# A change to a kernel

A Trainium2 kernel in raw Bass. Each change is traced through the code before it is run; then its result is given, and at the end why.

## The inputs

From the reference program:

~~~python
D_MODEL = 1024
BATCH = 1
SEQ = 512
DEPTH = 2
CHUNK = 64
RMS_EPS = 1e-6
S5_WIDTH = 512
S5_GROUP_CH = 16
S5_GROUPS = S5_WIDTH // S5_GROUP_CH
S5_STATE = 64
ML_HEADS = 4
ML_HEAD_DIM = 128
ML_WIDTH = ML_HEADS * ML_HEAD_DIM
ML_CONV = 4
AB_IN = S5_WIDTH + 3 * ML_WIDTH
AB_OUT = S5_WIDTH + ML_WIDTH
SWA_Q_HEADS = 16
SWA_KV_HEADS = 2
SWA_GROUP = SWA_Q_HEADS // SWA_KV_HEADS
SWA_HEAD_DIM = 64
SWA_WINDOW = 128
SWA_WIN_CHUNKS = SWA_WINDOW // CHUNK
SWA_QKV = (SWA_Q_HEADS + 2 * SWA_KV_HEADS) * SWA_HEAD_DIM
N_REL_BUCKETS = 32
REL_MAX_DIST = 128
D_FF = 2816
FFN_CONV = 3
N_EVEN = (DEPTH + 1) // 2
N_ODD = DEPTH // 2
kernel_name = 'hybrid_s5_mlstm_swa_convffn'
~~~

The reference program's inputs, by name, type and shape:

~~~text
x: float32 [1, 512, 1024]
rel_bias: float32 [32, 16]
norm_mix_g: float32 [2, 1024]
norm_ffn_g: float32 [2, 1024]
norm_final_g: float32 [1024]
ffn_w_up: float32 [2, 1024, 5632]
ffn_conv_w: float32 [2, 3, 2816]
ffn_conv_b: float32 [2, 2816]
ffn_w_down: float32 [2, 2816, 1024]
ab_w_in: float32 [1, 1024, 2048]
s5_log_dt: float32 [1, 32]
s5_a_re: float32 [1, 32, 64]
s5_a_im: float32 [1, 32, 64]
s5_b_re: float32 [1, 32, 64, 16]
s5_b_im: float32 [1, 32, 64, 16]
s5_c_re: float32 [1, 32, 16, 64]
s5_c_im: float32 [1, 32, 16, 64]
s5_d: float32 [1, 512]
s5_w_glu: float32 [1, 512, 512]
ml_conv_w: float32 [1, 4, 512]
ml_conv_b: float32 [1, 512]
ml_w_q: float32 [1, 4, 128, 128]
ml_w_k: float32 [1, 4, 128, 128]
ml_w_gates: float32 [1, 1536, 8]
ml_b_gates: float32 [1, 8]
ml_norm_g: float32 [1, 512]
ab_w_out: float32 [1, 1024, 1024]
swa_w_qkv: float32 [1, 1024, 1280]
swa_b_qkv: float32 [1, 1280]
swa_sinks: float32 [1, 16]
swa_w_o: float32 [1, 1024, 1024]
~~~

## The kernel

This version passes the check below. Parts that the changes do not touch are left out, as marked.

~~~python
from contextlib import ExitStack
import numpy as np
import concourse.bass as bass
from concourse import mybir
P = 128
SEQ = 512
DM = 1024
KB = DM // P
D_FF = 2816
FJ = D_FF // P
HEADS = 4
SB = SEQ // P
GROUPS, GCH, STATE = 32, 16, 64
PAIRS = GROUPS // 2
CH = P // GCH
NCH = SEQ // CH
SUP = 8
QH, AHD, WIN = 16, 64, 64
NC = SEQ // WIN
KW = 2 * WIN + 1
EPS = 1e-6
DEN_SCALE = EPS * P / DM
NUM_BANK = (6, 0, 6, 6)
Y_AFTER = ((), (), (0, 1), (2, 3))
EXPM_LOG = 10
T_IN, T_QK = 0, 16
T_YB = 17
T_GLU = 19
T_YA = 21
T_OUT = 23
T_UP = [27, 113]
T_DN = [T_UP[0] + 2 * FJ, T_UP[1] + 2 * FJ]
T_QKV = T_DN[0] + 3 * KB
NQKV = 10
T_WO = T_QKV + NQKV
T_END = T_DN[1] + 3 * KB
assert T_WO + KB == T_UP[1] and T_END % 2 == 1
O_IN, O_QK, O_GLU, O_OUT = 0, 16, 24, 28
O_UP = [36, 106]
O_DN = [O_UP[0] + 2 * FJ, O_UP[1] + 2 * FJ]
O_QKV = O_DN[0] + KB
O_WO = O_QKV + NQKV
assert O_WO + KB == O_UP[1]
RAWS, RING = 2, 4
IN_BANKS = 7
COLS = {}
def _col(name, n):
    COLS[name] = (sum(w for _, w in COLS.values()), n)
for _n, _w in (("g_mix0", KB), ("g_ffn0", KB), ("g_mix1", KB), ("g_ffn1", KB), ("g_fin", KB),
               ("fw0", 4 * FJ), ("fw1", 4 * FJ), ("mlw", 4 * HEADS), ("mlb", HEADS), ("mlg", HEADS),
               ("bqkv", NQKV), ("sink", QH // 2), ("bgate", 1), ("ddiag", GROUPS),
               ("ldt", PAIRS), ("are", PAIRS), ("aim", PAIRS), ("wg", 12 * 8)):
    _col(_n, _w)
NCOL = sum(w for _, w in COLS.values())
OUT_TILES = [T_YA, T_YA, T_YA + 1, T_YA + 1] + [T_OUT + k for k in range(4)]
OUT_SPLITS = [None, T_YA + RING, None, T_YA + 1 + RING] + [T_OUT + k + RING for k in range(4)]
WO_TILES = [T_WO + m for m in range(KB)]
WO_SPLITS = [T_WO + m + RING for m in range(KB)]
def used_count(t):
    return t + 1 if t < T_QK else t if t < T_GLU else t - 2
class Steps:
    def __init__(self, sem):
        self.sem, self.n, self.i, self.per = sem, 0, None, 0
    def up(self, ins):
        ins.then_inc(self.sem, 1)
        self.n += 1
    def value(self):
        return self.n if self.i is None else self.i * self.per + self.n
    def enter(self, i, per):
        self.i, self.per, self.base = i, per, self.n
    def leave(self, iters):
        assert self.n - self.base == self.per, (self.n - self.base, self.per)
        self.i, self.n = None, self.base + self.per * iters
def build(nc, wstream, xT, params, bc, consts, band, outT, u_scratch, y_scratch):
    f32, f32r = mybir.dt.float32, mybir.dt.float32r
    ACT, ALU, AX = mybir.ActivationFunctionType, mybir.AluOpType, mybir.AxisListType
    ctx = ExitStack()
    def sem(name):
        return ctx.enter_context(nc.semaphore(name))
    top = [nc.sbuf_base + (-nc.sbuf_base) % 64]
    def at(name, shape, offset, dt=f32):
        return nc.alloc_sbuf_tensor_at(name, shape, dt, offset=offset)
    def size(shape):
        return (int(np.prod(shape[1:])) * 4 + 63) // 64 * 64
    def sb(name, shape, dt=f32):
        o = top[0]
        top[0] += size(shape)
        return at(name, shape, o, dt)
# ... lines 89 to 91 left out
    xn_at = top[0]
# ... lines 93 to 95 left out
    ident, tri = con[:, 0, :], con[:, 1, :]
# ... lines 97 to 103 left out
    prm = sb("prm", [P, NCOL + 1])
    def col(name, j=0, parts=P):
        o = COLS[name][0] + j
        return prm[0:parts, o:o + 1]
    def cols(name, parts=P):
        o, n = COLS[name]
        return prm[0:parts, o:o + n]
    base = top[0]
    end = nc.sbuf_usable_end
    def plan(*items, start=base):
        o, out = start, []
        for name, shape, dt in items:
            out.append(at(name, shape, o, dt))
            o += size(shape)
        assert o <= end, (items[0][0], o - end)
        return out
# ... lines 120 to 126 left out
    (fre, fim, gre, gim, m1re, m1im, uc, uperm, xchi, xclo, sigo, xs, ksb) = plan(
        ("fre", F2, f32), ("fim", F2, f32), ("gre", F2, f32), ("gim", F2, f32),
        ("m1re", F2, f32), ("m1im", F2, f32), ("uc", [P, GROUPS, NCH], f32), ("uperm", [P, 4, SEQ], f32),
        ("xchi", [P, 4, SEQ], f32r), ("xclo", [P, 4, SEQ], f32r), ("sigo", [P, 4, SEQ], f32),
        ("xs", [P, 2, PAIRS, NCH + 1], f32), ("ksb", [P, GCH, GROUPS], f32))
# ... lines 132 to 134 left out
    qT = at("qT", [P, HEADS, SEQ], base + 4 * size(F2))
    kT = at("kT", [P, HEADS, SEQ], base + 5 * size(F2))
    vT = at("vT", [P, HEADS, SEQ], base + 6 * size(F2) + 8192)
# ... lines 138 to 144 left out
    bcp, xpad, cacc, xcf, ptmp, sm = plan(
        ("bcp", [P, 4, PAIRS * GCH], f32), ("xpad", [P, 3 + SEQ], f32), ("cacc", [P, SEQ], f32),
        ("xcf", [P, SEQ], f32), ("ptmp", [P, 4, 256], f32), ("sm", [P, 40, PAIRS], f32), start=tail)
    s5x_at = tail + 4096 + 2112 + 4096 + 4096 + 2560
    q_re, q_im = plan(("q_re", [P, SUP, PAIRS], f32), ("q_im", [P, SUP, PAIRS], f32),
                      start=s5x_at)
    keep_at = s5x_at + 1024
    acol, = plan(("acol", [P, SB, HEADS], f32), start=keep_at)
    qk2, aj2 = plan(("qk2", [P, 2 * PAIRS, SUP], f32), ("aj2", [P, 2 * PAIRS, SUP], f32), start=ssum_at)
    st1 = at("st1", [P, 2 * PAIRS, SUP], xn_at)
    st2 = at("st2", [P, 2 * PAIRS, SUP], xn_at + 1024)
    cdiag = at("cdiag", [P, 2, PAIRS, 2, GCH], xn_at + 4 * 2048)
    XD = [P, 2, PAIRS // 2, 2, NCH]
    xdiag = [at("xdiag0", XD, base + 6 * size(F2) + 8192), at("xdiag1", XD, xn_at + 8 * 2048)]
    hsq = at("hsq", [P, SEQ], xn_at + 2048)
    dsq = at("dsq", [P, 2, SEQ], xn_at + 2 * 2048)
    g8 = at("g8", [8, SEQ], xn_at + 6 * 2048)
    lf = at("lf", [HEADS, SEQ], xn_at + 7 * 2048)
    fcum = at("fcum", [HEADS, SEQ], xn_at + 14 * 2048)
    arow = at("arow", [HEADS, SEQ], xn_at + 15 * 2048)
    nmrow = at("nmrow", [HEADS, 2, SEQ], ssum_at - 4096)
    (aq, akd, avT, vwin, bandsb, sbuf2, pbuf, ptb, obuf, st) = plan(
        ("aq", [P, 8, SEQ], f32), ("akd", [P, 2, WIN + SEQ], f32), ("avT", [P, WIN + SEQ], f32),
        ("vwin", [P, NC, P], f32), ("bandsb", [P, 8, P], f32), ("sbuf2", [P, 2, 4, KW], f32),
        ("pbuf", [P, 4, 4, KW], f32), ("ptb", [P, 2, SEQ], f32), ("obuf", [P, 8, SEQ], f32),
        ("st", [P, 4, 3, 4], f32))
    assert base + 16384 + 2 * 2304 + 2304 + 2 * 4096 + 8 * 4096 + 16384 <= h_at
    outb = at("outb", [P, KB, SEQ], base)
    bank = [ctx.enter_context(nc.psum_tensor(f"bank{b}", [P, SEQ], f32)) for b in range(8)]
# ... lines 174 to 194 left out
    k_ready, k_copied, k_final, toep_clear, toep_built = (sem(n) for n in (
        "k_ready", "k_copied", "k_final", "toep_clear", "toep_built"))
    m1_ready, m1_copied = sem("m1_ready"), sem("m1_copied")
    s5in_ready, s5in_copied, scan_done = sem("s5in_ready"), sem("s5in_copied"), sem("scan_done")
    qk_ready, gates_ready, gates_copied, fsel_ready = (sem(n) for n in (
        "qk_ready", "gates_ready", "gates_copied", "fsel_ready"))
# ... lines 201 to 203 left out
        "acol_ready", "acol_copied", "vtok_ready", "vtok_copied"))
    nmb_ready, emb_ready, e_done, sc_ready, w_done, w_used = (sem(n) for n in (
        "nmb_ready", "emb_ready", "e_done", "sc_ready", "w_done", "w_used"))
    hsq_done, dsq_done, num_gated, floor_done, hms_ready, hms_added, hfac_done, yb_done = (sem(n) for n in (
        "hsq_done", "dsq_done", "num_gated", "floor_done", "hms_ready", "hms_added", "hfac_done", "yb_done"))
    y_ready, y_copied, y_saved, y_back, gelu_done = (sem(n) for n in (
        "y_ready", "y_copied", "y_saved", "y_back", "gelu_done"))
    gahi_done, galo_done, glu_ready, glusig_done, ya_done = (sem(n) for n in (
        "gahi_done", "galo_done", "glu_ready", "glusig_done", "ya_done"))
    x_back, cdiag_set, xdiag_zero, xdiag_set = (sem(n) for n in (
        "x_back", "cdiag_set", "xdiag_zero", "xdiag_set"))
    kdup_in = sem("kdup_in")
    qkv_done, vwin_ready, vwin_copied = sem("qkv_done"), sem("vwin_ready"), sem("vwin_copied")
    asc_ready, asc_read, asc_done, aexp_done, anorm_done, apt_ready, apt_copied, ao_ready, ao_copied = (sem(n) for n in (
        "asc_ready", "asc_read", "asc_done", "aexp_done", "anorm_done", "apt_ready", "apt_copied", "ao_ready", "ao_copied"))
    asum_inv = sem("asum_inv")
    out_done, out_saved = sem("out_done"), sem("out_saved")
    block = ctx.enter_context(nc.Block())
    def wait_tile_used(eng, t):
        if isinstance(t, tuple):
            eng.wait_ge(tile_used, t[1] * t[2] + used_count(t[0]))
        elif t == T_QK:
            eng.wait_ge(qk_ready, 8)
        elif t in (T_GLU, T_GLU + 1):
            eng.wait_ge(glu_ready, 2 * (t - T_GLU + 1))
        else:
            eng.wait_ge(tile_used, used_count(t))
    @block.sync
    def _(sp):
# ... lines 233 to 239 left out
        def load(t, s, need):
            sp.wait_ge(lo_done, need)
            sp.dma_start(raw[:, s, :], wstream[t]).then_inc(raw_in[s], 16)
        def loads(t0, t1):
            with sp.Fori(t0 // 2, t1 // 2) as r:
                need0, need1 = sp.snap(r * 2 - 1), sp.snap(r * 2)
                sp.wait_ge(lo_done, need0)
                sp.dma_start(raw[:, 0, :], pairs_of[r, 0]).then_inc(raw_in[0], 16)
                sp.wait_ge(lo_done, need1)
                sp.dma_start(raw[:, 1, :], pairs_of[r, 1]).then_inc(raw_in[1], 16)
# ... lines 250 to 255 left out
        for s in range(CH):
            src = u_scratch.rearrange("m (g i) s c -> i (m g) s c", i=GCH)[:, :, CH - 1 - s, :]
            sp.dma_start(uc[s * GCH:(s + 1) * GCH, :, :], src).then_inc(u_back, 16)
        loads(10, T_QK)
        load(T_QK, 0, T_QK - 1)
# ... lines 261 to 264 left out
        for t in range(CH):
            sp.dma_start(toep[(CH - 1 - t) * GCH:P, t, :, :],
                         ksb[0:(t + 1) * GCH, :, :]).then_inc(toep_built, 16)
        load(T_YA + 1, 0, T_YA)
        for half in range(2):
            sp.wait_ge(y_copied, 2 * half + 2)
            for s in range(CH):
                sp.dma_start(y_scratch.rearrange("g i s c -> s i g c")[s, :, 16 * half:16 * half + 16, :],
                             ysb[s * GCH:(s + 1) * GCH, 16 * half:16 * half + 16, :]).then_inc(y_saved, 16)
            sp.wait_ge(y_saved, 16 * CH * (half + 1))
            for m in (2 * half, 2 * half + 1):
                sp.dma_start(uperm[:, m, :], y_scratch.rearrange("(m g) i s c -> m (g i) (s c)", g=8)[m]
# ... lines 277 to 295 left out
    def _(pool):
        steps = Steps(pool_step)
        G = nc.gpsimd
        def do(ins):
            steps.up(ins)
        def settle():
            pool.wait_ge(pool_step, steps.value())
        G.memset(ones[:, :], 1.0)
        G.memset(prm[:, NCOL:NCOL + 1], EPS)
# ... lines 305 to 307 left out
        def sum_squares(first):
            for m in range(KB):
                add_square(KB * first + m, m)
        def add_square(n, m):
            pool.wait_ge(sq_done, n + 1)
            if m == 0:
                pool.wait_ge(mean_done, n // KB)
                G.tensor_copy(ssum[:, :], sq[:, m % 2, :]).then_inc(acc_done, 1)
            else:
                pool.wait_ge(acc_done, n)
                G.tensor_tensor(ssum[:, :], ssum[:, :], sq[:, m % 2, :], ALU.add).then_inc(acc_done, 1)
        pool.wait_ge(params_in, 16)
        S = [sm[:, j, :] for j in range(40)]
        lr, zr, zi, wr, wi, pr, pi, mr, mi, den, cr, ci = S[:12]
        T = S[12:16]
        li = cols("aim")
        def tt(o, a, b, op):
            do(G.tensor_tensor(o, a, b, op))
        def ts(o, a, s1, op0, s2=None, op1=ALU.bypass):
            if s2 is None:
                do(G.tensor_scalar(o, a, s1, None, op0))
            else:
                do(G.tensor_scalar(o, a, s1, s2, op0, op1))
        def cmul(orr, oi, ar, ai, br, bi, t):
            tt(t[0], ar, br, ALU.mult)
            tt(t[1], ai, bi, ALU.mult)
            tt(t[2], ar, bi, ALU.mult)
            tt(t[3], ai, br, ALU.mult)
            settle()
            tt(orr, t[0], t[1], ALU.subtract)
            tt(oi, t[2], t[3], ALU.add)
            settle()
# ... lines 340 to 368 left out
        settle()
        G.tensor_tensor(den, T[0], T[1], ALU.add).then_inc(lam_sq, 1)
        pool.wait_ge(lam_sq, 1)
        cmul(cr, ci, mr, mi, lr, wi, T)
# ... lines 373 to 378 left out
        def bro(ap, n):
            return ap.unsqueeze(1).to_broadcast([P, n, PAIRS])
# ... lines 381 to 385 left out
        B = [bcp[:, j, :].rearrange("p (a b) -> p a b", b=GCH) for j in range(4)]
        def wide(ap):
            return ap.unsqueeze(2).to_broadcast([P, PAIRS, GCH])
        def step_view(tensor, s):
            return tensor[:, :, s * GCH:(s + 1) * GCH]
# ... lines 391 to 396 left out
        settle()
        G.tensor_tensor(B[3], B[3], T3[0], ALU.subtract).then_inc(g_built, 1)
        pool.wait_ge(g_built, 1)
        pool.wait_ge(mean_done, 1)
# ... lines 401 to 410 left out
        ts(r2[:, 1, :, :], r2[:, 0, :, :], 1.0, ALU.mult)
        G.tensor_scalar(i2[:, 0, :, :], i2[:, 1, :, :], -1.0, None, ALU.mult).then_inc(prep_done, 1)
        pool.wait_ge(prep_done, 1)
        settle()
        pool.wait_ge(s5in_copied, 2)
        X = [xs[:, r, :, 1:NCH + 1].rearrange("p j (s i) -> p j s i", i=SUP) for r in range(2)]
        XX = xs[:, :, :, 1:NCH + 1].rearrange("p r j (s i) -> p (r j) s i", i=SUP)
        def axpy(dst, co, prev, a, b, shape):
            tt(a, co[0].to_broadcast(shape), prev[0], ALU.mult)
            half = [shape[0], PAIRS] + list(shape[2:])
            tt(b[:, 0:PAIRS], co[1][:, 0:PAIRS].to_broadcast(half), prev[1][1], ALU.mult)
            tt(b[:, PAIRS:], co[1][:, PAIRS:].to_broadcast(half), prev[1][0], ALU.mult)
            settle()
            tt(a, a, b, ALU.add)
            settle()
            tt(dst, dst, a, ALU.add)
            settle()
# ... lines 428 to 457 left out
    def _(act):
        steps = Steps(act_step)
        A = nc.scalar.activation
        def split_hi(t, i=0, per=0):
            act.wait_ge(raw_in[t % RAWS], i * (8 * per) + 16 * (t // RAWS + 1))
            if t >= RING:
                wait_tile_used(act, (t - RING, i, per) if per else t - RING)
            A(whi[:, t % RING, :], raw[:, t % RAWS, :], ACT.Copy).then_inc(hi_done, 1)
        def square(src, n, slot, i=0, per=0):
            if n >= 2:
                act.wait_ge(acc_done, i * per + n - 1)
            A(sq[:, slot, :], src, ACT.Square).then_inc(sq_done, 1)
        def root_mean_square(n):
            A(warm[:, :], prm[:, NCOL:NCOL + 1], ACT.Sqrt)
            act.wait_ge(mean_done, n + 1)
            if n:
                act.wait_ge(out_freed, (0, O_IN + 16, O_DN[0], O_WO, O_DN[1])[n])
            A(rstd[:, :], bank[7][:, :], ACT.Sqrt, bias=prm[:, NCOL:NCOL + 1]).then_inc(rms_done, 1)
        def operand_hi(src, g):
            for m in range(KB):
                A(xhi[:, m, :], src[:, m, :], ACT.Copy, scale=col(g, m)).then_inc(xhi_done, 1)
# ... lines 479 to 531 left out
        def decay(hd, s):
            act.wait_ge(nmb_ready, hd + 1)
            if hd:
                act.wait_ge(w_done, SB * (hd - 1) + s + 1)
            A(ebuf[:, s, P * s:], bank[2][:, P * s:], ACT.Exp, bias=acol[:, s, hd:hd + 1]).then_inc(e_done, 1)
        def head_squares(hd):
            act.wait_ge(w_used, SB * (hd + 1))
            if hd:
                act.wait_ge(hms_ready, hd)
            A(hsq[:, :], bank[NUM_BANK[hd]][:, :], ACT.Square).then_inc(hsq_done, 1)
            if hd >= 2:
                act.wait_ge(yb_done, hd - 1)
            A(dsq[:, hd % 2, :], bank[NUM_BANK[hd] + 1][:, :], ACT.Square, scale=DEN_SCALE ** 0.5).then_inc(dsq_done, 1)
        def head_factor(hd):
            act.wait_ge(hms_added, hd + 1)
            steps.up(A(dsq[:, hd % 2, :], dsq[:, hd % 2, :], ACT.Ln, scale=float(DM // P)))
            act.wait_ge(act_step, steps.value())
            A(dsq[:, hd % 2, :], dsq[:, hd % 2, :], ACT.Exp, scale=-0.5).then_inc(hfac_done, 1)
        def head_hi(hd):
            act.wait_ge(o_scaled, hd + 1)
            A(xhi[:, 4 + hd, :], hb[:, hd % 2, :], ACT.Copy).then_inc(ybhi_done, 1)
        def s5_output(q):
            act.wait_ge(y_ready, q + 1)
            A(ysb[:, 8 * q:8 * q + 8, :],
              bank[q % 2][:, :].rearrange("p (g c) -> p g c", c=NCH), ACT.Copy).then_inc(y_copied, 1)
        def s5_states():
            act.wait_ge(scan_done, 1)
            act.wait_ge(xdiag_zero, 1)
            for half in range(2):
                for r in range(2):
                    A(xdiag[half][0:STATE, r, :, 0, :], xs[0:STATE, r, 8 * half:8 * half + 8, 0:NCH],
                      ACT.Copy).then_inc(xdiag_set, 1)
# ... lines 564 to 584 left out
        for half in range(2):
            act.wait_ge(y_back, 16 * 2 * (half + 1))
            for m in (2 * half, 2 * half + 1):
                A(uperm[:, m, :], uperm[:, m, :], ACT.Gelu_apprx_tanh).then_inc(gelu_done, 1)
# ... lines 589 to 591 left out
        for half in range(2):
            split_hi(T_YA + half)
        def gate(m):
            act.wait_ge(glu_ready, m + 1)
            A(gsig[:, m, :], bank[4 + m][:, :], ACT.Sigmoid).then_inc(glusig_done, 1)
        def gated_hi(m):
            act.wait_ge(out_freed, O_GLU + m + 1)
            A(xhi[:, m, :], yaf[:, m, :], ACT.Copy).then_inc(yahi_done, 1)
# ... lines 600 to 608 left out
        def residual_squares(splits, o0, n, g):
            for m in range(KB):
                if m < KB - 1 and splits[m]:
                    split_hi(splits[m])
                act.wait_ge(out_freed, o0 + m + 1)
                if m == KB - 1:
                    operand_hi(h, g)
                square(h[:, m, :], KB * n + m, m % 2)
            split_hi(splits[-1])
# ... lines 618 to 629 left out
            def down(i, last):
                for s in range(12):
                    if not (last and s >= 8):
                        split_hi(d0 + s + RING, i, 12)
                    if s % 3 == 2:
                        m = s // 3
                        act.wait_ge(out_freed, i * 4 + (O_DN[l] + m + 1))
                        square(h[:, i * 4 + s // 3, :], KB * n + s // 3, (s // 3) % 2, i, 4)
                        if l == 0:
                            o = COLS["g_mix1"][0] + m
                            A(xhi[:, i * 4 + m, :], h[:, i * 4 + m, :], ACT.Copy,
                              scale=prm[:, bass.ds(i * 4 + o, 1)]).then_inc(xhi_done, 1)
# ... lines 642 to 691 left out
    def _(dve):
        steps = Steps(dve_step)
        V = nc.vector
        def settle():
            dve.wait_ge(dve_step, steps.value())
        def split_lo(t, i=0, per=0):
            dve.wait_ge(hi_done, i * per + (t + 1))
            V.tensor_tensor(wlo[:, t % RING, :], raw[:, t % RAWS, :], whi[:, t % RING, :].bitcast(f32),
                            ALU.subtract).then_inc(lo_done, 1)
        def operand_lo(src, g, k):
            for m in range(KB):
                dve.wait_ge(xhi_done, KB * k + m + 1)
                V.scalar_tensor_tensor(out=xlo[:, m, :], in0=src[:, m, :], scalar=col(g, m),
                                       in1=xhi[:, m, :].bitcast(f32), op0=ALU.mult,
                                       op1=ALU.subtract).then_inc(xlo_done, 1)
        def row_factor(n):
            dve.wait_ge(rms_done, n + 1)
            V.reciprocal(rstd[:, :], rstd[:, :]).then_inc(rstd_done, 1)
            dve.wait_ge(rstd_done, n + 1)
        dve.wait_ge(params_in, 16)
        for t in range(RING):
            dve.wait_ge(x_in[t], 16)
            for m in (2 * t, 2 * t + 1):
                dve.wait_ge(xhi_done, m + 1)
                V.scalar_tensor_tensor(out=xlo[:, m, :], in0=xin[:, m, :], scalar=col("g_mix0", m),
                                       in1=xhi[:, m, :].bitcast(f32), op0=ALU.mult,
                                       op1=ALU.subtract).then_inc(xlo_done, 1)
            split_lo(t)
        for m in range(KB):
            dve.wait_ge(sq_done, m + 1)
            if m:
                dve.wait_ge(acc_done, m)
                V.tensor_tensor(ssum[:, :], ssum[:, :], sq[:, m % 2, :], ALU.add).then_inc(acc_done, 1)
            else:
                V.tensor_copy(ssum[:, :], sq[:, 0, :]).then_inc(acc_done, 1)
# ... lines 727 to 731 left out
        for t in range(16):
# ... lines 733 to 743 left out
            elif t < 8:
# ... lines 745 to 759 left out
                V.tensor_tensor(xclo[:, m, :], xcf[:, :], xchi[:, m, :].bitcast(f32),
                                ALU.subtract).then_inc(xclo_done, 1)
            elif t < 12:
                if m == 0:
                    dve.wait_ge(u_saved, 16)
                V.tensor_tensor(vT[:, m, :], src[:, :], rstd[:, :], ALU.mult).then_inc(out_freed, 1)
            else:
                V.tensor_tensor(sigo[:, m, :], src[:, :], rstd[:, :], ALU.mult).then_inc(out_freed, 1)
# ... lines 768 to 779 left out
        def read_out(s):
            pw, pv = (q[:, s, :].unsqueeze(2).to_broadcast([P, PAIRS, GCH]) for q in (q_re, q_im))
            for o, a, b in zip(T4, (c_re, c_im, c_im, c_re), (pw, pv, pw, pv)):
                steps.up(V.tensor_tensor(o, a, b, ALU.mult))
            settle()
            steps.up(V.tensor_tensor(fre[:, :, s * GCH:(s + 1) * GCH], T4[0], T4[1], ALU.add))
            steps.up(V.tensor_tensor(fim[:, :, s * GCH:(s + 1) * GCH], T4[2], T4[3], ALU.subtract))
            settle()
        for s in range(3):
            read_out(s)
        for b in range(8):
            dve.wait_ge(qk_ready, b + 1)
            V.tensor_copy((qT if b < 4 else kT)[:, b % 4, :], bank[b % 4][:, :]).then_inc(out_freed, 1)
        split_lo(T_QK + RING)
        for s in range(3, CH):
            read_out(s)
        dve.wait_ge(gates_ready, 1)
        V.tensor_scalar(g8[:, :], bank[4][0:8, :], col("bgate", 0, 8), None, ALU.add).then_inc(gates_copied, 1)
        dve.wait_ge(lnf_done, 1)
        steps.up(V.scalar_tensor_tensor(out=lf[:, :], in0=bank[5][0:HEADS, :], scalar=0.0, in1=lf[:, :],
                                        op0=ALU.min, op1=ALU.subtract))
        settle()
        steps.up(V.tensor_tensor_scan(fcum[:, :], ones[0:HEADS, 0:1].to_broadcast([HEADS, SEQ]), lf[:, :], 0.0,
                                      ALU.mult, ALU.add))
        settle()
        steps.up(V.tensor_tensor(arow[:, :], g8[0:HEADS, :], fcum[:, :], ALU.subtract))
        settle()
        steps.up(V.tensor_tensor_scan(lf[:, :], arow[:, :], arow[:, :], 0.0, ALU.max, ALU.max))
        settle()
        V.tensor_tensor(nmrow[:, 1, :], lf[:, :], fcum[:, :], ALU.add).then_inc(sum_rows, 1)
        V.tensor_scalar(nmrow[:, 0, :], lf[:, :], -1.0, None, ALU.mult).then_inc(rows_done, 1)
        dve.wait_ge(acol_ready, 1)
        V.tensor_copy(acol[:, :, :], bank[4][:, 0:SB * HEADS].rearrange("p (s h) -> p s h", h=HEADS)
                      ).then_inc(acol_copied, 1)
        dve.wait_ge(k_ready, 1)
        V.tensor_copy(ksb[:, :, :], bank[6][:, :].rearrange("p (g i) -> p i g", i=GCH)).then_inc(k_copied, 1)
        skip = cacc[0:GCH, :].rearrange("p (i g) -> p i g", i=GCH)
        steps.up(V.tensor_tensor(skip, ident[0:GCH, 0:GCH].unsqueeze(2).to_broadcast([GCH, GCH, GROUPS]),
                                 cols("ddiag", GCH).unsqueeze(1).to_broadcast([GCH, GCH, GROUPS]), ALU.mult))
        dve.wait_ge(k_copied, 1)
        settle()
        V.tensor_tensor(ksb[0:GCH, :, :], ksb[0:GCH, :, :], skip, ALU.add).then_inc(k_final, 1)
        def weights(k):
            hd, s = k // SB, k % SB
            dve.wait_ge(e_done, k + 1)
            diag = ebuf[:, s, P * s:P * (s + 1)]
            steps.up(V.scalar_tensor_tensor(out=diag, in0=diag, scalar=1.0, in1=tri, op0=ALU.min, op1=ALU.mult))
            settle()
            dve.wait_ge(sc_ready, k + 1)
            if k >= 2:
                dve.wait_ge(w_used, k - 1)
            V.scalar_tensor_tensor(out=wbuf[:, k % 2, 0:SEQ - P * s], in0=bank[4 + k % 2][:, 0:SEQ - P * s],
                                   scalar=float(P) ** -0.5, in1=ebuf[:, s, P * s:],
                                   op0=ALU.mult, op1=ALU.mult).then_inc(w_done, 1)
        def head_gate(hd):
            dve.wait_ge(hsq_done, hd + 1)
            V.tensor_tensor(hb[:, hd % 2, :], bank[NUM_BANK[hd]][:, :], sigo[:, hd, :], ALU.mult).then_inc(num_gated, 1)
            dve.wait_ge(emb_ready, hd + 1)
            dve.wait_ge(dsq_done, hd + 1)
            V.scalar_tensor_tensor(out=dsq[:, hd % 2, :], in0=bank[3][:, :], scalar=DEN_SCALE,
                                   in1=dsq[:, hd % 2, :], op0=ALU.mult, op1=ALU.max).then_inc(floor_done, 1)
        def head_sum(hd):
            dve.wait_ge(hms_ready, hd + 1)
            dve.wait_ge(floor_done, hd + 1)
            V.tensor_tensor(dsq[:, hd % 2, :], dsq[:, hd % 2, :], bank[3][:, :], ALU.add).then_inc(hms_added, 1)
        def head_scale(hd):
            dve.wait_ge(num_gated, hd + 1)
            dve.wait_ge(hfac_done, hd + 1)
            V.tensor_tensor(hb[:, hd % 2, :], hb[:, hd % 2, :], dsq[:, hd % 2, :], ALU.mult).then_inc(o_scaled, 1)
        def head_lo(hd):
            dve.wait_ge(ybhi_done, hd + 1)
            V.tensor_tensor(xlo[:, 4 + hd, :], hb[:, hd % 2, :], xhi[:, 4 + hd, :].bitcast(f32),
                            ALU.subtract).then_inc(yb_done, 1)
        for m in range(HEADS):
            dve.wait_ge(sigo_done, m + 1)
# ... lines 855 to 857 left out
        for hd in range(HEADS):
# ... lines 859 to 867 left out
            if hd == 2:
                dve.wait_ge(scan_done, 1)
                dve.wait_ge(xdiag_zero, 1)
                for half in range(2):
                    for r in range(2):
                        V.tensor_copy(xdiag[half][STATE:P, r, :, 1, :],
                                      xs[STATE:P, r, 8 * half:8 * half + 8, 0:NCH]).then_inc(xdiag_set, 1)
            if hd + 1 < HEADS:
                weights(SB * (hd + 1))
# ... lines 877 to 882 left out
        for m in range(4):
            dve.wait_ge(gahi_done, m + 1)
            V.tensor_tensor(xlo[:, m, :], uperm[:, m, :], xhi[:, m, :].bitcast(f32),
                            ALU.subtract).then_inc(galo_done, 1)
        for half in range(2):
            wait_tile_used(dve, T_YB + half)
            split_lo(T_YA + half)
        def gated_lo(m):
            dve.wait_ge(yahi_done, m + 1)
            V.tensor_tensor(xlo[:, m, :], yaf[:, m, :], xhi[:, m, :].bitcast(f32),
                            ALU.subtract).then_inc(ya_done, 1)
        def gated(m):
            dve.wait_ge(glusig_done, m + 1)
            V.tensor_tensor(yaf[:, m, :].rearrange("p (c s) -> p c s", s=CH),
                            uperm[:, m, :].rearrange("p (s c) -> p c s", s=CH),
                            gsig[:, m, :].rearrange("p (s c) -> p c s", s=CH), ALU.mult).then_inc(out_freed, 1)
# ... lines 899 to 907 left out
        def residual(tiles, splits, o0, g, n):
            for m in range(KB):
                wait_tile_used(dve, tiles[m])
                if m < KB - 1 and splits[m]:
                    split_lo(splits[m])
                V.tensor_tensor(h[:, m, :], h[:, m, :], bank[(o0 + m) % 4][:, :], ALU.add).then_inc(out_freed, 1)
            dve.wait_ge(out_freed, o0 + KB)
            operand_lo(h, g, n)
            split_lo(splits[-1])
            row_factor(n)
        def mlp(l):
            t0, d0, fw = T_UP[l], T_DN[l], "fw%d" % l
            V.memset(gpad[:, 0:2], 0.0)
            with dve.Fori(0, FJ // 2) as i:
                steps.enter(i, 4)
                for jj in range(2):
                    j = FJ * l + jj
                    def tap(k):
                        o = COLS[fw][0] + FJ * k + jj
                        return prm[:, bass.ds(i * 2 + o, 1)]
# ... lines 928 to 939 left out
                    V.scalar_tensor_tensor(out=cbuf[:, :], in0=gpad[:, 0:SEQ], scalar=tap(0),
                                           in1=cbuf[:, :], op0=ALU.mult, op1=ALU.add).then_inc(conv_done, 1)
                    wait_tile_used(dve, (t0 + 2 * jj + 1, i, 4))
                    split_lo(t0 + 2 * jj + 1 + RING, i, 4)
# ... lines 944 to 949 left out
                    V.tensor_tensor(alo[:, i * 2 + jj, :], abuf[:, :], ahi[:, i * 2 + jj, :].bitcast(f32),
                                    ALU.subtract).then_inc(alo_done, 1)
            steps.leave(FJ // 2)
            def down(i, last):
                for s in range(12):
# ... lines 955 to 957 left out
                    if s % 3 == 2:
                        m = s // 3
                        V.tensor_tensor(h[:, i * 4 + m, :], h[:, i * 4 + m, :], bank[(O_DN[l] + m) % 4][:, :],
                                        ALU.add).then_inc(out_freed, 1)
                        if l == 0:
                            o = COLS["g_mix1"][0] + m
                            dve.wait_ge(out_freed, i * 4 + (O_DN[0] + m + 1))
                            dve.wait_ge(xhi_done, i * 4 + (2 * KB + m + 1))
                            V.scalar_tensor_tensor(
                                out=xlo[:, i * 4 + m, :], in0=h[:, i * 4 + m, :],
                                scalar=prm[:, bass.ds(i * 4 + o, 1)], in1=xhi[:, i * 4 + m, :].bitcast(f32),
                                op0=ALU.mult, op1=ALU.subtract).then_inc(xlo_done, 1)
            if l == 0:
                with dve.Fori(0, 2) as i:
# ... lines 972 to 982 left out
        for m in range(NQKV):
# ... lines 984 to 1000 left out
            dst = avT[:, WIN:] if m == 1 else aq[:, m - 2, :]
            V.tensor_tensor(dst, src[:, :], rstd[:, :], ALU.mult).then_inc(out_freed, 1)
            dve.wait_ge(out_freed, O_QKV + m + 1)
            V.tensor_scalar(dst, dst, col("bqkv", m), None, ALU.add).then_inc(qkv_done, 1)
        dve.wait_ge(band_in, 16)
        for kv in range(2):
            steps.up(V.tensor_copy(sbuf2[:, kv, :, KW - 1], cols("sink")[:, 4 * kv:4 * kv + 4]))
        def scores(w):
# ... lines 1009 to 1014 left out
            V.scalar_tensor_tensor(
                out=s4, in0=bank[4 + w % 2][:, :].rearrange("p (j k) -> p j k", k=P), scalar=float(AHD) ** -0.5,
                in1=bandsb[:, 4 * kv:4 * kv + 4, :], op0=ALU.mult, op1=ALU.add).then_inc(asc_read, 1)
            dve.wait_ge(asc_read, w + 1)
            if c == 0:
# ... lines 1020 to 1024 left out
            settle()
            V.tensor_scalar(nmx, nmx, -1.0, None, ALU.mult).then_inc(asc_done, 1)
        def invert(w):
            dve.wait_ge(aexp_done, w + 1)
            V.reciprocal(st[:, w % 4, 2, :], st[:, w % 4, 1, :]).then_inc(asum_inv, 1)
# ... lines 1030 to 1034 left out
        for m in range(KB):
            dve.wait_ge(oahi_done, m + 1)
            V.tensor_tensor(xlo[:, m, :], obuf[:, m, :], xhi[:, m, :].bitcast(f32),
                            ALU.subtract).then_inc(oalo_done, 1)
        residual(WO_TILES, WO_SPLITS, O_WO, "g_ffn1", 3)
        mlp(1)
# ... lines 1041 to 1045 left out
    def _(pe):
        MM = nc.tensor.matmul
        def block3(dst, slot, b, rhi, rlo, start, stop):
            wh, wl = whi[:, slot, b * P:(b + 1) * P], wlo[:, slot, b * P:(b + 1) * P]
            MM(dst, wh, rhi, start=start, stop=False)
            MM(dst, wh, rlo, start=False, stop=False)
            return MM(dst, wl, rhi, start=False, stop=stop)
        def product(t, o, i=0, per=0, fresh=None):
            pe.wait_ge(lo_done, i * per + (t + 1))
            if o >= 4:
                pe.wait_ge(out_freed, i * per + (o - 3))
            for b in range(KB):
                if fresh is not None:
                    pe.wait_ge(fresh[0], fresh[1] + b + 1)
                ins = block3(bank[o % 4][:, :], t % RING, b, xhi[:, b, :], xlo[:, b, :], b == 0, b == KB - 1)
            ins.then_inc(tile_used, 1)
        def mean(n):
            pe.wait_ge(acc_done, KB * (n + 1))
            MM(bank[7][:, :], mean_w[:, :], ssum[:, :], start=True, stop=True).then_inc(mean_done, 1)
        def transpose(dst, src, k):
            return nc.tensor.transpose(dst, src, ident[0:k, 0:k])
        pe.wait_ge(consts_set, 1)
# ... lines 1068 to 1089 left out
        pe.wait_ge(g_built, 1)
        for b in range(8):
            if b >= 2:
                pe.wait_ge(m1_copied, b - 1)
            for k in range(4):
                ins = transpose(bank[5 + b % 2][:, k * P:(k + 1) * P],
                                (gre if b < 4 else gim)[:, 4 * (b % 4) + k, :], P)
            ins.then_inc(m1_ready, 1)
        pe.wait_ge(m1_copied, 8)
        pe.wait_ge(u_back, 16 * CH)
        pe.wait_ge(rstd_done, 1)
        for r, m1 in enumerate((m1re, m1im)):
            for g in list(range(0, GROUPS, 2)) + list(range(1, GROUPS, 2)):
                p0, j = STATE * (g % 2), g // 2
                ins = MM(bank[4 + 2 * r + j // 8][p0:p0 + STATE, (j % 8) * NCH:(j % 8 + 1) * NCH],
                         m1[:, j, p0:p0 + STATE], uc[:, g, :], start=True, stop=True)
            ins.then_inc(s5in_ready, 1)
        pe.wait_ge(lo_done, T_QK + 1)
        pe.wait_ge(xclo_done, HEADS)
        for b in range(8):
            pe.wait_ge(out_freed, max(O_QK, O_QK + b - 3))
            block3(bank[b % 4][:, :], T_QK % RING, b, xchi[:, b % 4, :], xclo[:, b % 4, :], True,
                   True).then_inc(qk_ready, 1)
        pe.wait_ge(s5in_copied, 2)
        for hd in range(HEADS):
            if hd >= 2:
                pe.wait_ge(vtok_copied, hd - 1)
            for s in range(SB):
                ins = transpose(bank[6 + hd % 2][:, s * P:(s + 1) * P], vT[:, hd, s * P:(s + 1) * P], P)
            ins.then_inc(vtok_ready, 1)
        pe.wait_ge(out_freed, O_QK + 8)
        for k in range(12):
            ins = MM(bank[4][0:8, :], cols("wg")[:, 8 * k:8 * k + 8], (qT, kT, vT)[k % 3][:, k // 3, :],
                     start=k == 0, stop=k == 11)
        ins.then_inc(gates_ready, 1)
        pe.wait_ge(gates_copied, 1)
        MM(bank[5][0:HEADS, :], ident[0:8, HEADS:8], g8[:, :], start=True, stop=True).then_inc(fsel_ready, 1)
        pe.wait_ge(vtok_copied, HEADS)
        pe.wait_ge(cdiag_set, 2)
        for j in range(PAIRS):
            dst = bank[6][:, 2 * j * GCH:2 * (j + 1) * GCH]
            for r, g in enumerate((gre, gim)):
                ins = MM(dst, g[:, j, :], cdiag[:, r, j, :, :].rearrange("p f i -> p (f i)"),
                         start=r == 0, stop=r == 1)
        ins.then_inc(k_ready, 1)
        pe.wait_ge(rows_done, 1)
        for s in range(SB):
            ins = transpose(bank[4][:, s * HEADS:(s + 1) * HEADS], arow[:, s * P:(s + 1) * P], HEADS)
        ins.then_inc(acol_ready, 1)
        def broadcast_row(hd, row):
            pick = ident[0:HEADS, hd:hd + 1].to_broadcast([HEADS, P])
            if row == 0:
                pe.wait_ge(e_done, SB * hd) if hd else None
            else:
                pe.wait_ge(hms_added, hd) if hd else None
            MM(bank[2 + row][:, :], pick, nmrow[:, row, :], start=True, stop=True).then_inc(
                (nmb_ready, emb_ready)[row], 1)
        def head_scores(k):
            hd, s = k // SB, k % SB
            if k >= 2:
                pe.wait_ge(w_done, k - 1)
            MM(bank[4 + k % 2][:, 0:SEQ - P * s], kT[:, hd, s * P:(s + 1) * P], qT[:, hd, s * P:],
               start=True, stop=True).then_inc(sc_ready, 1)
        def mean_square(hd):
            pe.wait_ge(hsq_done, hd + 1)
            pe.wait_ge(floor_done, hd + 1)
            MM(bank[3][:, :], mean_w[:, :], hsq[:, :], start=True, stop=True).then_inc(hms_ready, 1)
        def s5_output(q):
            pe.wait_ge(toep_built, 16 * CH)
# ... lines 1159 to 1170 left out
        broadcast_row(0, 0)
        pe.wait_ge(k_copied, 1)
        head_scores(0)
        head_scores(1)
        pe.wait_ge(emrow_done, 1)
        for hd in range(HEADS):
            for s in range(SB):
# ... lines 1178 to 1184 left out
                MM(bank[NUM_BANK[hd]][:, P * s:], vtok[:, hd, s, :], w, start=s == 0, stop=s == SB - 1)
                MM(bank[NUM_BANK[hd] + 1][:, P * s:], ones[:, :], w, start=s == 0, stop=s == SB - 1).then_inc(w_used, 1)
                if k + 2 < SB * HEADS:
                    head_scores(k + 2)
# ... lines 1189 to 1210 left out
        for half in range(2):
            pe.wait_ge(galo_done, 2 * (half + 1))
            for m in range(4):
                for b in (2 * half, 2 * half + 1):
# ... lines 1215 to 1301 left out
def _tile(w):
    k = w.shape[0] // P
    return w.reshape(k, P, P).transpose(1, 0, 2).reshape(P, k * P)
def _tiles(w):
    return [_tile(w[:, c:c + P]) for c in range(0, w.shape[1], P)]
def _columns(v):
    return v.reshape(-1, P).T
def _bucket():
    rel = (np.arange(2 * WIN)[None, :] - WIN) - np.arange(WIN)[:, None]
    n = np.abs(rel)
    scaled = np.log(np.maximum(n, 1) / 8) / np.log(128 / 8) * 8
    large = np.minimum(8 + scaled.astype(np.int32), 15)
    return (rel > 0).astype(np.int32) * 16 + np.where(n < 8, n, large)
def kernel(**inputs):
# ... lines 1316 to 1323 left out
    stream.append(np.concatenate(blocks, axis=1))
    glu = _tiles(a["s5_w_glu"][0])
    out = _tiles(a["ab_w_out"][0])
    half = 4 * P
# ... lines 1328 to 1331 left out
    def mlp(l):
        up = _tiles(a["ffn_w_up"][l])
        out = []
        for j in range(FJ):
            out += [up[j], up[FJ + j]]
        for w in _tiles(a["ffn_w_down"][l]):
            for k0, k1 in ((0, 8), (8, 15), (15, FJ)):
                part = w[:, k0 * P:k1 * P]
                out.append(np.concatenate([part, np.zeros((P, (8 - k1 + k0) * P), f32)], axis=1))
        return out
# ... lines 1342 to 1351 left out
    def pairs(v):
        v = v.reshape((PAIRS, P) + v.shape[2:])
        return np.moveaxis(v, 0, 1)
    prm = np.zeros((P, NCOL), f32)
    def put(name, v):
        o, n = COLS[name]
        assert v.shape[1] == n, name
        prm[:v.shape[0], o:o + n] = v
# ... lines 1360 to 1362 left out
    put("g_ffn1", _columns(a["norm_ffn_g"][1]))
    put("g_fin", _columns(a["norm_final_g"]))
    for l in range(2):
        put("fw%d" % l, np.concatenate([_columns(a["ffn_conv_w"][l][k]) for k in range(3)]
                                       + [_columns(a["ffn_conv_b"][l])], axis=1))
    put("mlw", np.stack([_columns(a["ml_conv_w"][0][k]) for k in range(4)], axis=2).reshape(P, 4 * HEADS))
    put("mlb", _columns(a["ml_conv_b"][0]))
    put("mlg", _columns(a["ml_norm_g"][0]))
    put("bqkv", _columns(bqkv[order]))
    put("sink", np.repeat(a["swa_sinks"][0].reshape(QH // 2, 2).T, WIN, axis=0))
    put("bgate", a["ml_b_gates"][0].reshape(8, 1))
    put("ddiag", a["s5_d"][0].reshape(GROUPS, GCH).T)
    put("ldt", pairs(np.repeat(a["s5_log_dt"][0][:, None], STATE, axis=1)))
    put("are", pairs(a["s5_a_re"][0]))
    put("aim", pairs(a["s5_a_im"][0]))
    put("wg", a["ml_w_gates"][0].reshape(12, P, 8).transpose(1, 0, 2).reshape(P, 96))
    bc = np.stack([pairs(a["s5_b_re"][0]), pairs(a["s5_b_im"][0]),
                   pairs(a["s5_c_re"][0].transpose(0, 2, 1)), pairs(a["s5_c_im"][0].transpose(0, 2, 1))], axis=1)
    bc = np.ascontiguousarray(bc.reshape(P, 4, PAIRS * GCH))
    consts = np.stack([np.eye(P, dtype=f32), np.triu(np.ones((P, P), f32))], axis=1)
    band = a["rel_bias"][_bucket()]
    band = band.transpose(2, 0, 1).reshape(QH // 2, 2 * WIN, 2 * WIN).transpose(1, 0, 2)
    xT = a["x"][0].T.reshape(KB, P, SEQ).transpose(1, 0, 2)
    nc = bacc.Bacc("TRN2", target_bir_lowering=False, num_devices=1)
    dt = mybir.dt.float32
    arrays = {"wstream": wstream, "xT": xT, "params": prm, "bc": bc, "consts": consts, "band": band}
    arrays = {k: np.ascontiguousarray(v) for k, v in arrays.items()}
    aps = {k: nc.dram_tensor(k, v.shape, dt, kind="ExternalInput").ap() for k, v in arrays.items()}
    outT = nc.dram_tensor("outT", (P, KB, SEQ), dt, kind="ExternalOutput").ap()
    u_scratch = nc.dram_tensor("u_scratch", (4, P, CH, NCH), dt, kind="Internal").ap()
    y_scratch = nc.dram_tensor("y_scratch", (GROUPS, GCH, CH, NCH), dt, kind="Internal").ap()
# ... lines 1394 to 1398 left out
~~~

## The check

Each version is built for the chip and then run in the instruction-level simulator with its race detector on. The run must end, and the outputs must be finite and agree with the reference within bounds. A version can fail by a data race, a semaphore race, a deadlock, NaN or inf, wrong values, a read of memory that it has not written, or a refusal by the build. The simulator fills memory that was never written with NaN and refuses most reads of bytes that still belong to an earlier tile.

## Change 1, to the kernel above

~~~diff
--- before.py
+++ after.py
@@ -49,7 +49,8 @@
 for _n, _w in (("g_mix0", KB), ("g_ffn0", KB), ("g_mix1", KB), ("g_ffn1", KB), ("g_fin", KB),
                ("fw0", 4 * FJ), ("fw1", 4 * FJ), ("mlw", 4 * HEADS), ("mlb", HEADS), ("mlg", HEADS),
                ("bqkv", NQKV), ("sink", QH // 2), ("bgate", 1), ("ddiag", GROUPS),
-               ("ldt", PAIRS), ("are", PAIRS), ("aim", PAIRS), ("wg", 12 * 8)):
+               ("ldt", PAIRS), ("are", PAIRS), ("aim", PAIRS), ("wg", 12 * 8),
+               ("selg", 8)):
     _col(_n, _w)
 NCOL = sum(w for _, w in COLS.values())
 OUT_TILES = [T_YA, T_YA, T_YA + 1, T_YA + 1] + [T_OUT + k for k in range(4)]
@@ -158,7 +159,7 @@
     xdiag = [at("xdiag0", XD, base + 6 * size(F2) + 8192), at("xdiag1", XD, xn_at + 8 * 2048)]
     hsq = at("hsq", [P, SEQ], xn_at + 2048)
     dsq = at("dsq", [P, 2, SEQ], xn_at + 2 * 2048)
-    g8 = at("g8", [8, SEQ], xn_at + 6 * 2048)
+    g8 = at("g8", [104, SEQ], xn_at + 6 * 2048)
     lf = at("lf", [HEADS, SEQ], xn_at + 7 * 2048)
     fcum = at("fcum", [HEADS, SEQ], xn_at + 14 * 2048)
     arow = at("arow", [HEADS, SEQ], xn_at + 15 * 2048)
@@ -213,6 +214,7 @@
     x_back, cdiag_set, xdiag_zero, xdiag_set = (sem(n) for n in (
         "x_back", "cdiag_set", "xdiag_zero", "xdiag_set"))
     kdup_in = sem("kdup_in")
+    kt_copied, kt_ready = sem("kt_copied"), sem("kt_ready")
     qkv_done, vwin_ready, vwin_copied = sem("qkv_done"), sem("vwin_ready"), sem("vwin_copied")
     asc_ready, asc_read, asc_done, aexp_done, anorm_done, apt_ready, apt_copied, ao_ready, ao_copied = (sem(n) for n in (
         "asc_ready", "asc_read", "asc_done", "aexp_done", "anorm_done", "apt_ready", "apt_copied", "ao_ready", "ao_copied"))
@@ -794,7 +796,7 @@
         for s in range(3, CH):
             read_out(s)
         dve.wait_ge(gates_ready, 1)
-        V.tensor_scalar(g8[:, :], bank[4][0:8, :], col("bgate", 0, 8), None, ALU.add).then_inc(gates_copied, 1)
+        V.tensor_scalar(g8[:, :], bank[4][0:104, :], col("bgate", 0, 104), None, ALU.add).then_inc(gates_copied, 1)
         dve.wait_ge(lnf_done, 1)
         steps.up(V.scalar_tensor_tensor(out=lf[:, :], in0=bank[5][0:HEADS, :], scalar=0.0, in1=lf[:, :],
                                         op0=ALU.min, op1=ALU.subtract))
@@ -802,7 +804,8 @@
         steps.up(V.tensor_tensor_scan(fcum[:, :], ones[0:HEADS, 0:1].to_broadcast([HEADS, SEQ]), lf[:, :], 0.0,
                                       ALU.mult, ALU.add))
         settle()
-        steps.up(V.tensor_tensor(arow[:, :], g8[0:HEADS, :], fcum[:, :], ALU.subtract))
+        dve.wait_ge(fsel_ready, 2)
+        steps.up(V.tensor_tensor(arow[:, :], bank[4][0:HEADS, :], fcum[:, :], ALU.subtract))
         settle()
         steps.up(V.tensor_tensor_scan(lf[:, :], arow[:, :], arow[:, :], 0.0, ALU.max, ALU.max))
         settle()
@@ -812,7 +815,9 @@
         V.tensor_copy(acol[:, :, :], bank[4][:, 0:SB * HEADS].rearrange("p (s h) -> p s h", h=HEADS)
                       ).then_inc(acol_copied, 1)
         dve.wait_ge(k_ready, 1)
-        V.tensor_copy(ksb[:, :, :], bank[6][:, :].rearrange("p (g i) -> p i g", i=GCH)).then_inc(k_copied, 1)
+        V.tensor_copy(xcf[:, :], bank[6][:, :]).then_inc(kt_copied, 1)
+        dve.wait_ge(kt_ready, 1)
+        V.tensor_copy(ksb[:, :, :], bank[7][:, :].rearrange("p (g i) -> p i g", i=GCH)).then_inc(k_copied, 1)
         skip = cacc[0:GCH, :].rearrange("p (i g) -> p i g", i=GCH)
         steps.up(V.tensor_tensor(skip, ident[0:GCH, 0:GCH].unsqueeze(2).to_broadcast([GCH, GCH, GROUPS]),
                                  cols("ddiag", GCH).unsqueeze(1).to_broadcast([GCH, GCH, GROUPS]), ALU.mult))
@@ -1099,7 +1104,7 @@
         pe.wait_ge(u_back, 16 * CH)
         pe.wait_ge(rstd_done, 1)
         for r, m1 in enumerate((m1re, m1im)):
-            for g in list(range(0, GROUPS, 2)) + list(range(1, GROUPS, 2)):
+            for g in range(GROUPS):
                 p0, j = STATE * (g % 2), g // 2
                 ins = MM(bank[4 + 2 * r + j // 8][p0:p0 + STATE, (j % 8) * NCH:(j % 8 + 1) * NCH],
                          m1[:, j, p0:p0 + STATE], uc[:, g, :], start=True, stop=True)
@@ -1119,23 +1124,32 @@
             ins.then_inc(vtok_ready, 1)
         pe.wait_ge(out_freed, O_QK + 8)
         for k in range(12):
-            ins = MM(bank[4][0:8, :], cols("wg")[:, 8 * k:8 * k + 8], (qT, kT, vT)[k % 3][:, k // 3, :],
-                     start=k == 0, stop=k == 11)
+            q = k % 4
+            ins = MM(bank[4][32 * q:32 * q + 8, :], cols("wg")[:, 8 * k:8 * k + 8],
+                     (qT, kT, vT)[k % 3][:, k // 3, :], start=k < 4, stop=k >= 8)
         ins.then_inc(gates_ready, 1)
         pe.wait_ge(gates_copied, 1)
-        MM(bank[5][0:HEADS, :], ident[0:8, HEADS:8], g8[:, :], start=True, stop=True).then_inc(fsel_ready, 1)
+        for half, dst in ((1, bank[5]), (0, bank[4])):
+            MM(dst[0:HEADS, :], cols("selg", 104)[:, 4 * half:4 * half + HEADS], g8[:, :],
+               start=True, stop=True).then_inc(fsel_ready, 1)
         pe.wait_ge(vtok_copied, HEADS)
         pe.wait_ge(cdiag_set, 2)
-        for j in range(PAIRS):
-            dst = bank[6][:, 2 * j * GCH:2 * (j + 1) * GCH]
+        for jb in range(4):
             for r, g in enumerate((gre, gim)):
-                ins = MM(dst, g[:, j, :], cdiag[:, r, j, :, :].rearrange("p f i -> p (f i)"),
-                         start=r == 0, stop=r == 1)
+                for q in range(4):
+                    j = 4 * jb + q
+                    ins = MM(bank[6][32 * q:32 * q + 32, jb * P:(jb + 1) * P],
+                             cdiag[:, r, j, :, :].rearrange("p f i -> p (f i)"), g[:, j, :],
+                             start=jb == 0 and r == 0, stop=jb == 3 and r == 1)
         ins.then_inc(k_ready, 1)
         pe.wait_ge(rows_done, 1)
         for s in range(SB):
             ins = transpose(bank[4][:, s * HEADS:(s + 1) * HEADS], arow[:, s * P:(s + 1) * P], HEADS)
         ins.then_inc(acol_ready, 1)
+        pe.wait_ge(kt_copied, 1)
+        for jb in range(4):
+            ins = transpose(bank[7][:, jb * P:(jb + 1) * P], xcf[:, jb * P:(jb + 1) * P], P)
+        ins.then_inc(kt_ready, 1)
         def broadcast_row(hd, row):
             pick = ident[0:HEADS, hd:hd + 1].to_broadcast([HEADS, P])
             if row == 0:
@@ -1372,6 +1386,7 @@
     put("sink", np.repeat(a["swa_sinks"][0].reshape(QH // 2, 2).T, WIN, axis=0))
     put("bgate", a["ml_b_gates"][0].reshape(8, 1))
     put("ddiag", a["s5_d"][0].reshape(GROUPS, GCH).T)
+    put("selg", (np.arange(P)[:, None] % 32 == np.arange(8)[None, :]).astype(f32))
     put("ldt", pairs(np.repeat(a["s5_log_dt"][0][:, None], STATE, axis=1)))
     put("are", pairs(a["s5_a_re"][0]))
     put("aim", pairs(a["s5_a_im"][0]))
~~~

### Trace

1. Hunks in order.
 - COLS gains `("selg", 8)` at the end, so NCOL rises by 8.
 - `g8` goes from 8 to 104 partitions at `xn_at + 6 * 2048`.
 - New semaphores `kt_copied` and `kt_ready`.
 - DVE bias add reads `bank[4][0:104, :]`.
 - `arow` reads `bank[4][0:HEADS, :]` after `fsel_ready` reaches 2.
 - DVE copies bank 6 to `xcf`, waits, then builds `ksb` from bank 7.
 - The s5in loop visits g in plain order.
 - The gate matmuls go to four quadrants of bank 4, and two select matmuls go to banks 5 and 4.
 - The k matmuls swap operands and go to quadrants of bank 6.
 - Four transposes of `xcf` go to bank 7.
 - The host fills `selg`.

2. Space for `selg`. The old NCOL is 40+176+16+4+4+10+8+1+32+48+96 = 435, so `prm` held 436 words, 1744 bytes, padded to 1792. The new one is 444 words, 1776 bytes, also padded to 1792. `base` does not move. `put("selg", ...)` gives a [128, 8] array, which meets `v.shape[1] == n`. The names in `cols` and `col` follow from COLS, and the EPS column stays at index NCOL.

3. `g8` on partitions 8 to 103: does anything else hold those bytes? `cdiag` is 2*16*2*16*4 = 4096 bytes and spans 4*2048 to 6*2048. `lf` starts at 7*2048, `xdiag1` at 8*2048, `dsq` ends at 4*2048. Among the printed tensors nothing overlaps 6*2048 to 7*2048. The allocations on the left-out lines around `xn_at` are not judged. If this is operand storage, the products of the input projection that read it come earlier on PE than `gates_ready`, which DVE awaits.

4. Reordered s5in loop. For g = 0, 1, 2: p0 = 0, 64, 0 and j = 0, 0, 1; the last is g = 31, p0 = 64, j = 15. Each is `start=True, stop=True`, so a clear of bits harms no open group. Bank 4 with j = 0 to 7 receives columns 0 to 511 on partitions 0-63 and 64-127. The increment still sits on the last matmul, g = 31, and the Trainium skill's TensorE page states that matmuls complete in program order. Different column tiles may share a bank, and the row span is the full 128 in both.

5. Gate matmuls. k = 0 gives q = 0, start; k = 3 gives q = 3 at partition 96, start; k = 4 gives q = 0, accumulating; k = 8 to 11 stop. Each quadrant sums three k values, and the operand index `k % 3` with block `k // 3` is unchanged. Do four open groups in one bank clear each other? The Trainium skill's PSUM page makes the zero region bank × written quadrants, and M = 8 rounds to one quadrant, so they are independent. Output starts 0, 32, 64, 96 are the legal column positions.

6. Are `bank[4][0:104]` rows 8-31, 40-63 and 72-95 written? The gate matmuls do not write their data. The s5in matmuls of step 4 filled all 128 partitions and all 512 columns of bank 4, earlier on PE, and PE passes `s5in_copied` 2 before the gates. No printed line writes bank 4 in between. So the read returns stale finite values, not NaN. DVE reads after `gates_ready`, on the last matmul.

7. Do those stale rows reach the result? `selg[p, c]` is 1 where p % 32 equals c, c below 8. Rows with p % 32 of 8 or more are zero in all columns, and finite times zero is zero. Column c picks p = c, 32+c, 64+c, 96+c, all below 104. `bgate` is put only in rows 0-7 over a zeroed `prm`, so the bias is added once. The full sum returns.

8. Select matmuls. Half 1 runs first, columns 4-7 into bank 5, then half 0, columns 0-3 into bank 4. K is 104 on both operands, starting at partition 0. PE waits `gates_copied` 1, so DVE has finished reading bank 4. The ACT wait on `fsel_ready` is left out; a wait of 1 is met by the bank 5 matmul, the same product as before. DVE waits 2 before `arow`, which has one PSUM input and one SBUF input. `settle()` before it covers `fcum`. The acol transposes overwrite bank 4 only after `rows_done`, issued past a settled `arow`.

9. k matmuls, layout. Formerly dst[p, 32j + (f i)] summed g[k, j, p] times cdiag. Now `bank[6][32q + (f i), 128jb + p]` holds the same sum with j = 4jb + q. Flags: jb = 0, r = 0 starts each quadrant and clears the bits of its whole 2 KiB row. jb = 0, r = 1 adds. jb = 1, r = 0 has no start and finds cleared bits in columns 128-255, so it overwrites; r = 1 adds. jb = 3, r = 1 stops. Does stale vtok data of bank 6 leak in? The bits are clear at the first write of each column block, so no.

10. Transposes. Block jb of `xcf` gives bank 7 [p, 128jb + 32q + (f i)] = column 32j + (f i), exactly the former bank 6 layout that `rearrange("p (g i) -> p i g")` expects. Input, identity and output are fp32. Bank 7 last held s5in and vtok data; PE has passed `s5in_copied` 2 and `vtok_copied` HEADS. Head 0 next uses banks 6 and 7 after `pe.wait_ge(k_copied, 1)`, whose increment follows the bank 7 read.

11. `xcf` bytes. It sits at tail + 8256 for 2048 bytes, beside `cacc`, which `skip` uses just afterwards, and `ptmp`. The printed earlier reader is the DVE xclo subtraction, which uses `xchi`; its wait is left out. `keep_at` and `s5x_at` lie beyond `sm`. Any alias placed by left-out lines cannot be checked. PE reads `xcf` after `kt_copied` 1, so no bytes are read before the copy completes.

12. Could the new handshake form a cycle? PE: `k_ready`, wait `rows_done`, `acol_ready`, wait `kt_copied`, `kt_ready`, wait `k_copied`. DVE: `rows_done`, wait `acol_ready`, wait `k_ready`, `kt_copied`, wait `kt_ready`, `k_copied`. Each wait's increment stands earlier on the other queue. DVE's `arow` wait for 2 precedes `rows_done`, and both select matmuls come before PE's `rows_done` wait; their prerequisite `gates_copied` is earlier on DVE. `cdiag_set` does come between on PE, but after both selects. No cycle follows.

13. PSUM collisions between engines. While DVE reads bank 6 into `xcf`, PE writes banks 4 and waits. While PE transposes into bank 7, DVE is stopped at `kt_ready`. While DVE reads bank 4 for `arow`, PE writes bank 6. ACT's work on bank 5 meets no new PE write there.

14. Weighing. No fault was found. The riskiest new access is the read of 104 partitions of bank 4, of which only 32 hold fresh sums; the s5in loop's full-bank writes and the zero rows of `selg` close it. What remains is unseen aliasing of `xcf` or `g8` and an unseen builder rule about output partition 96. The forecast is a pass.

Verdict before the run: it passes the check (chance of passing: 88 in 100).

### Result

The version passed the check. It also gave the right result on a Trainium2 chip.

## Why change 1 passed

A near version failed with a data race:

~~~text
PsumBankConflict: PSUM bank conflict (core 0): PE WRITE(bank5) and the earlier PE WRITE(bank5) both use PSUM bank 5, partitions 0-31, and nothing orders them: the earlier instruction is PE instruction #546 and engine PE is only synchronized with PE instructions through #545. PSUM collision: two Tensor Engine matmuls from different row tiles (stationary operands at SBUF partitions 0 and 32, tiling mode 32x32) write the same PSUM bank quadrant (partitions 0-3 and 0-3) without ordering. The PE array runs different row tiles of one tiling mode concurrently; on trn2 this is NRT error 1004 (PSUM_COLLISION) at 4 or more fp32 columns per matmul and silently wrong sums at 1-2 columns.
[cut]
~~~

From that version to this one:

~~~diff
--- before.py
+++ after.py
@@ -50,5 +50,6 @@
                ("fw0", 4 * FJ), ("fw1", 4 * FJ), ("mlw", 4 * HEADS), ("mlb", HEADS), ("mlg", HEADS),
                ("bqkv", NQKV), ("sink", QH // 2), ("bgate", 1), ("ddiag", GROUPS),
-               ("ldt", PAIRS), ("are", PAIRS), ("aim", PAIRS), ("wg", 12 * 8)):
+               ("ldt", PAIRS), ("are", PAIRS), ("aim", PAIRS), ("wg", 12 * 8),
+               ("selg", 8)):
     _col(_n, _w)
 NCOL = sum(w for _, w in COLS.values())
@@ -1130,8 +1131,6 @@
         pe.wait_ge(gates_copied, 1)
         for half, dst in ((1, bank[5]), (0, bank[4])):
-            for q in range(4):
-                ins = MM(dst[0:HEADS, :], ident[32 * q:32 * q + 8, 32 * q + 4 * half:32 * q + 4 * half + HEADS],
-                         g8[32 * q:32 * q + 8, :], start=q == 0, stop=q == 3)
-            ins.then_inc(fsel_ready, 1)
+            MM(dst[0:HEADS, :], cols("selg", 104)[:, 4 * half:4 * half + HEADS], g8[:, :],
+               start=True, stop=True).then_inc(fsel_ready, 1)
         pe.wait_ge(vtok_copied, HEADS)
         pe.wait_ge(cdiag_set, 2)
@@ -1388,4 +1387,5 @@
     put("bgate", a["ml_b_gates"][0].reshape(8, 1))
     put("ddiag", a["s5_d"][0].reshape(GROUPS, GCH).T)
+    put("selg", (np.arange(P)[:, None] % 32 == np.arange(8)[None, :]).astype(f32))
     put("ldt", pairs(np.repeat(a["s5_log_dt"][0][:, None], STATE, axis=1)))
     put("are", pairs(a["s5_a_re"][0]))
~~~

The place most likely to break is the gathering of four gate sums that lie on partitions 0, 32, 64 and 96 of `g8`. The near version did it with `for q in range(4)`, taking `g8[32 * q:32 * q + 8, :]` and a slice of `ident` at partition 32q, all accumulating into `dst[0:HEADS, :]`. Those are four 8-row operands in four row tiles with one target.

The message names the pair: two PE writes to bank 5, partitions 0-3, stationary operands at partitions 0 and 32, the earlier being #546. That matches q = 0 and q = 1 of the bank 5 group.

The rule comes from the message and the PSUM page of the Trainium skill: different row tiles of one tiling mode must not write one bank and quadrant at the same time, and software must order them. The TensorE page's statement that matmuls start and complete in program order did not protect the pair.

The passing version has `cols("selg", 104)[:, 4 * half:4 * half + HEADS]` against `g8[:, :]`, `start=True, stop=True`. The sum over quadrants happens inside one matmul with a 104-row contraction from partition 0, so each target bank gets one write. `selg` is 1 where p % 32 equals the column, so each column takes four rows and zeroes the rest. The run on the chip was right too.

The trace in hindsight. The forecast was right. Steps 6 to 8 decided it: 104 rows hold finite data, `selg` picks c, 32+c, 64+c and 96+c, and each half is one matmul. Step 8 recorded K = 104 from partition 0 but never asked about row tiles, the risk that the near version met; step 14 ranked the read of bank 4 above it.

Step 13 is false in "PE writes banks 4 and waits": DVE passes `dve.wait_ge(acol_ready, 1)` before copying bank 6, so the bank 4 transposes are complete and PE only waits. That is harmless.

Steps 3, 8 and 11 left aliasing and the ACT wait on `fsel_ready` to left-out lines, and step 12 ruled out a cycle without naming the setter of `cdiag_set`, which is not printed; the pass settles them for this version. Output partition 96 is accepted.

To carry over. When partial sums are spread over partition quadrants and gathered by TensorE, check whether several matmuls with stationary operands at different 32-row starts accumulate into one PSUM bank and quadrant. One matmul whose contraction spans all the quadrants leaves no such pair.
